# Output projection rebuilt as a half-depth seven-product scheme with weight sums formed by accumulating DMAs, plus pool, bank and span-planner changes around it

A Trainium2 kernel in Tile, reviewed for correctness before it was run.

## The reference

~~~python
import jax
import jax.numpy as jnp
from jax import lax
import numpy as np
D_MODEL = 1024
BATCH = 1
SEQ = 512
DEPTH = 2
A_HEADS = 4
A_KDIM = 128
A_VDIM = 128
A_CHUNK = 64
B_GROUPS = 4
B_GDIM = 128
B_CHUNK = 128
C_QHEADS = 8
C_KVHEADS = 2
C_HDIM = 64
C_WINDOW = 128
C_BLOCK = 128
ROPE_THETA = 500000.0
ROPE_DIM = C_HDIM // 4
N_BRANCH = 3
D_FF = 4 * D_MODEL
EPS = 1e-6
A_KW = A_HEADS * A_KDIM
A_VW = A_HEADS * A_VDIM
B_W = B_GROUPS * B_GDIM
C_QW = C_QHEADS * C_HDIM
C_KVW = C_KVHEADS * C_HDIM
BRANCH_W = A_VW
SPLIT_SIZES = (A_KW, A_VW, A_KW, A_KW, A_VW, B_W, B_W, C_QW, C_KVW, C_KVW, N_BRANCH * D_MODEL)
D_IN = sum(SPLIT_SIZES)
kernel_name = 'hybrid_hgrn2_gmlp_swa_encoder'
def rms_norm(x, w):
    xf = x.astype(jnp.float32)
    y = xf * lax.rsqrt(jnp.mean(xf * xf, axis=-1, keepdims=True) + EPS)
    return (y * w.astype(jnp.float32)).astype(x.dtype)
def layer_norm(x):
    xf = x.astype(jnp.float32)
    xc = xf - jnp.mean(xf, axis=-1, keepdims=True)
    return (xc * lax.rsqrt(jnp.mean(xc * xc, axis=-1, keepdims=True) + EPS)).astype(x.dtype)
def partial_rope(t, pos):
    half = ROPE_DIM // 2
    inv = ROPE_THETA ** (-jnp.arange(half, dtype=jnp.float32) * (2.0 / ROPE_DIM))
    ang = pos[:, None] * inv[None, :]
    cos = jnp.cos(ang)[None, :, None, :]
    sin = jnp.sin(ang)[None, :, None, :]
    tf = t[..., :ROPE_DIM].astype(jnp.float32)
    t1, t2 = tf[..., :half], tf[..., half:]
    rot = jnp.concatenate([t1 * cos - t2 * sin, t2 * cos + t1 * sin], axis=-1)
    return jnp.concatenate([rot.astype(t.dtype), t[..., ROPE_DIM:]], axis=-1)
def window_attention(q, k, v, sink):
    bsz, s_len = q.shape[0], q.shape[1]
    nb = s_len // C_BLOCK
    grp = C_QHEADS // C_KVHEADS
    qb = q.reshape(bsz, nb, C_BLOCK, C_KVHEADS, grp, C_HDIM)
    pad = ((0, 0), (C_BLOCK, C_BLOCK), (0, 0), (0, 0))
    def band(t):
        tp = jnp.pad(t, pad).reshape(bsz, nb + 2, C_BLOCK, C_KVHEADS, C_HDIM)
        return jnp.concatenate([tp[:, :-2], tp[:, 1:-1], tp[:, 2:]], axis=2)
    kb, vb = band(k), band(v)
    scores = jnp.einsum('bnqhgd,bnkhd->bnhgqk', qb, kb).astype(jnp.float32) * (C_HDIM ** -0.5)
    blk = jnp.arange(nb)[:, None, None]
    qpos = blk * C_BLOCK + jnp.arange(C_BLOCK)[None, :, None]
    kpos = (blk - 1) * C_BLOCK + jnp.arange(3 * C_BLOCK)[None, None, :]
    mask = (jnp.abs(qpos - kpos) <= C_WINDOW) & (kpos >= 0) & (kpos < s_len)
    scores = jnp.where(mask[None, :, None, None], scores, -jnp.inf)
    sink_l = sink.astype(jnp.float32).reshape(C_KVHEADS, grp)[None, None, :, :, None, None]
    m = jnp.maximum(jnp.max(scores, axis=-1, keepdims=True), sink_l)
    p = jnp.exp(scores - m)
    p = p / (jnp.sum(p, axis=-1, keepdims=True) + jnp.exp(sink_l - m))
    o = jnp.einsum('bnhgqk,bnkhd->bnqhgd', p.astype(v.dtype), vb)
    return o.reshape(bsz, s_len, C_QW)
def hgrn2_gate(z, lb):
    zf = z.astype(jnp.float32)
    log_f = jnp.logaddexp(jnp.log(lb), jnp.log1p(-lb) + jax.nn.log_sigmoid(zf))
    key = (1.0 - lb) * jax.nn.sigmoid(-zf)
    return log_f, key
def gated_linear_scan(q, k, v, log_f):
    n, s_len = q.shape[0], q.shape[1]
    nc = s_len // A_CHUNK
    def to_chunks(t):
        return t.reshape(n, nc, A_CHUNK, A_HEADS, t.shape[-1]).transpose(1, 0, 3, 2, 4)
    qc, kc, vc = to_chunks(q), to_chunks(k), to_chunks(v)
    bc = jnp.cumsum(to_chunks(log_f), axis=3)
    tri = jnp.tril(jnp.ones((A_CHUNK, A_CHUNK), dtype=bool))
    def step(state, inp):
        qt, kt, vt, bt = inp
        b_last = bt[:, :, -1:, :]
        o_inter = jnp.einsum('nhck,nhkv->nhcv', qt * jnp.exp(bt), state)
        diff = bt[:, :, :, None, :] - bt[:, :, None, :, :]
        decay = jnp.exp(jnp.where(tri[:, :, None], diff, -jnp.inf))
        attn = jnp.einsum('nhtk,nhsk,nhtsk->nhts', qt, kt, decay)
        o_intra = jnp.einsum('nhts,nhsv->nhtv', attn, vt)
        state = jnp.exp(b_last[:, :, 0, :])[..., None] * state + jnp.einsum(
            'nhsk,nhsv->nhkv', kt * jnp.exp(b_last - bt), vt)
        return state, o_inter + o_intra
    state0 = jnp.zeros((n, A_HEADS, A_KDIM, A_VDIM), jnp.float32)
    _, o = lax.scan(step, state0, (qc, kc, vc, bc))
    return o.transpose(1, 0, 3, 2, 4).reshape(n, s_len, A_HEADS, A_VDIM)
def hgrn2_bidirectional(q, i, zf_fwd, zf_bwd, lb):
    bsz, s_len = q.shape[0], q.shape[1]
    shp = (bsz, s_len, A_HEADS, A_KDIM)
    qf = q.astype(jnp.float32).reshape(shp)
    vf = i.astype(jnp.float32).reshape(bsz, s_len, A_HEADS, A_VDIM)
    lf_f, k_f = hgrn2_gate(zf_fwd.reshape(shp), lb[0])
    lf_b, k_b = hgrn2_gate(zf_bwd.reshape(shp), lb[1])
    def flip(t):
        return t[:, ::-1]
    o = gated_linear_scan(
        jnp.concatenate([qf, flip(qf)], axis=0),
        jnp.concatenate([k_f, flip(k_b)], axis=0),
        jnp.concatenate([vf, flip(vf)], axis=0),
        jnp.concatenate([lf_f, flip(lf_b)], axis=0))
    return o[:bsz] + flip(o[bsz:])
def spatial_gating(u, v, w_s, b_s):
    bsz, s_len = u.shape[0], u.shape[1]
    nb = s_len // B_CHUNK
    vn = layer_norm(v).reshape(bsz, nb, B_CHUNK, B_GROUPS, B_GDIM)
    mixed = jnp.einsum('bnpgc,gqp->bnqgc', vn, w_s) + b_s.T[None, None, :, :, None]
    return u * mixed.reshape(bsz, s_len, B_W)
def setup_inputs(seed: int = 0) -> dict:
    key = jax.random.key(seed)
    ks = jax.random.split(key, 14)
    f32 = jnp.float32
    def nrm(k, shape, scale):
        return jax.random.normal(k, shape, f32) * scale
    return {
        'x': nrm(ks[0], (BATCH, SEQ, D_MODEL), 1.0),
        'w_in': nrm(ks[1], (DEPTH, D_MODEL, D_IN), D_MODEL ** -0.5),
        'ln1': 1.0 + nrm(ks[2], (DEPTH, D_MODEL), 0.02),
        'lb_logits': nrm(ks[3], (DEPTH, 2, A_KW), 0.5),
        'a_norm': 1.0 + nrm(ks[4], (DEPTH, A_VDIM), 0.02),
        'w_s': nrm(ks[5], (DEPTH, B_GROUPS, B_CHUNK, B_CHUNK), B_CHUNK ** -0.5),
        'b_s': 1.0 + nrm(ks[6], (DEPTH, B_GROUPS, B_CHUNK), 0.1),
        'sink': nrm(ks[7], (DEPTH, C_QHEADS), 0.5),
        'w_br': nrm(ks[8], (DEPTH, N_BRANCH, BRANCH_W, D_MODEL), BRANCH_W ** -0.5),
        'w_out': nrm(ks[9], (DEPTH, D_MODEL, D_MODEL), D_MODEL ** -0.5),
        'ln2': 1.0 + nrm(ks[10], (DEPTH, D_MODEL), 0.02),
        'w_up': nrm(ks[11], (DEPTH, D_MODEL, D_FF), D_MODEL ** -0.5),
        'w_down': nrm(ks[12], (DEPTH, D_FF, D_MODEL), D_FF ** -0.5),
        'final_norm': 1.0 + nrm(ks[13], (D_MODEL,), 0.02),
    }
def reference(x, w_in, ln1, lb_logits, a_norm, w_s, b_s, sink, w_br, w_out, ln2, w_up, w_down, final_norm):
    bsz, s_len = x.shape[0], x.shape[1]
    pos = jnp.arange(s_len, dtype=jnp.float32)
    p = jax.nn.softmax(lb_logits.astype(jnp.float32), axis=0)
    cum = jnp.cumsum(p, axis=0)
    lower = (cum - cum[0:1]).reshape(DEPTH, 2, A_HEADS, A_KDIM)
    offsets = np.cumsum(SPLIT_SIZES)[:-1].tolist()
    for l in range(DEPTH):
        xn = rms_norm(x, ln1[l])
        z = xn @ w_in[l]
        a_q, a_i, a_ff, a_fb, a_g, b_u, b_v, c_q, c_k, c_v, gz = jnp.split(z, offsets, axis=-1)
        o_a = hgrn2_bidirectional(a_q, a_i, a_ff, a_fb, lower[l])
        y_a = (rms_norm(o_a, a_norm[l]) * jax.nn.silu(a_g.astype(jnp.float32).reshape(o_a.shape)))
        y_a = y_a.astype(x.dtype).reshape(bsz, s_len, A_VW)
        y_b = spatial_gating(jax.nn.gelu(b_u), jax.nn.gelu(b_v), w_s[l], b_s[l])
        qh = partial_rope(c_q.reshape(bsz, s_len, C_QHEADS, C_HDIM), pos)
        kh = partial_rope(c_k.reshape(bsz, s_len, C_KVHEADS, C_HDIM), pos)
        vh = c_v.reshape(bsz, s_len, C_KVHEADS, C_HDIM)
        y_c = window_attention(qh, kh, vh, sink[l])
        gates = jax.nn.sigmoid(gz.reshape(bsz, s_len, N_BRANCH, D_MODEL))
        merged = (gates[:, :, 0] * (y_a @ w_br[l, 0])
                  + gates[:, :, 1] * (y_b @ w_br[l, 1])
                  + gates[:, :, 2] * (y_c @ w_br[l, 2]))
        x = x + merged @ w_out[l]
        hn = rms_norm(x, ln2[l])
        x = x + jnp.square(jax.nn.relu(hn @ w_up[l])) @ w_down[l]
    return rms_norm(x, final_norm)
_drawn_inputs = setup_inputs
def setup_inputs(seed=0):
    import zlib
    import numpy as np
    out = dict(_drawn_inputs(seed))
    spreads = {}
    factors = {}
    for name, (base, spread) in spreads.items():
        noise = np.random.default_rng([zlib.crc32(name.encode()), seed]).standard_normal(out[name].shape)
        drawn = base * np.exp(spread * noise) if base else spread * noise
        out[name] = jnp.asarray(drawn.astype(out[name].dtype))
    for name, factor in factors.items():
        out[name] = (out[name] * factor).astype(out[name].dtype)
    return out
~~~

## The kernel before

This version passed the check below.

Parts that the change does not touch are left out, as marked.

~~~python
import contextlib
import math
import numpy as np
import concourse.bass as bass
from concourse import mybir
F32 = mybir.dt.float32
F32R = mybir.dt.float32r
U8 = mybir.dt.uint8
AF = mybir.ActivationFunctionType
ALU = mybir.AluOpType
P = 128
S = 512
D = 1024
KT = D // P
DEPTH = 2
NH = 4
EPS = 1e-6
CW = 1024
GA = 0.044715
GC = 0.7978845608028654
NEG = -3.0e38
LEVELS = [1, 2, 4, 8, 16, 32, 64]
A_Q, A_I, A_FF, A_FB, A_G, B_U, B_V = [i * 512 for i in range(7)]
C_Q, C_K, C_V, G_Z = 3584, 4096, 4224, 4352
def ap_of(t, off, dims):
    return bass.AP(tensor=t.tensor, offset=t.offset + off, ap=[t.ap[0]] + dims)
def _chunk_keys():
    res = []
    for l in range(DEPTH):
        res += [(l, "bu", i) for i in range(4)]
        res += [(l, "un", u, q, i) for u in range(3) for q in range(4) for i in range(2)]
        for h in range(NH):
            res += [(l, "f", h, 0), (l, "f", h, 1), (l, "q", h)]
        res += [(l, "ck"), (l, "cv")] + [(l, "cq", j) for j in range(4)]
        for d in range(KT):
            res += [(l, "gz", d)] + [(l, "yb", d // 2)] * (d % 2 == 0)
        res += [(l, "ag", h) for h in range(NH)]
        res += [(l, "y", br, fl, i) for br in (2, 0) for fl in range(2) for i in range(2)]
        res += [(l, "wo", fl, i) for fl in range(2) for i in range(4)]
        for qd in range(4):
            res += [(l, "up", qd, f) for f in range(8)]
            res += [(l, "dn", qd, q, i) for q in range(4) for i in range(2)]
    return res
CHUNK = {k: i for i, k in enumerate(_chunk_keys())}
LEAD = 20000.0
class Order:
    def __init__(self, tc):
        self.tc, self.slots, self.spans = tc, {}, []
        self.opened, self.closed, self.kept = {}, {}, []
    def insts(self):
        return self.tc.nc.cur_bb.bb.instructions
    def mark(self):
        return len(self.insts())
    def tile(self, p, shape, dt, tag, name, bufs=1):
        t = p.tile(shape, dt, tag=tag, bufs=bufs, name=name)
        self.slots[t.tensor.name if hasattr(t, "tensor") else t.name] = (id(p), tag), bufs
        return t
    def enter(self, p):
# ... lines 59 to 151 left out
    def plan(self, ops, a, b, rank, head, fed_at):
# ... lines 153 to 190 left out
        for n in sorted(seg, key=lambda n: -n.at):
# ... lines 192 to 197 left out
            dead[n.at] = min(d, nominal[n.at]) if n.eng == "PE" else d
        wait = {at: len(p) for at, p in pre.items()}
        est = {n.at: fed_at if any(a - 300 < p < a for p in n.pre) else 0.0 for n in seg}
        ready = {e: [] for e in ("PE", "DVE", "Activation", "Pool", "SP")}
        for n in seg:
            if not wait[n.at]:
                ready[n.eng].append(n.at)
        fed = {e: [n.at for n in seg if n.eng == e and any(ops[p].eng == "PE" for p in pre[n.at])] for e in ("DVE", "Activation")}
        free = dict.fromkeys(ready, 0.0)
        free["PE"] = head
        given = dict.fromkeys(chain, 0)
        left = {t: len([u for u in self.users[t] if u in inside]) for l in chain.values() for t in l}
        for t in self.slots:
            u = self.users.get(t)
            if u and u[0] < a <= u[-1] < b:
                left[t] = len([x for x in u if x in inside])
        gone = {}
        under = {}
        for key in chain:
            at = self.opened.get(key[0], 0)
            if at >= a:
                under[key] = [t for o in chain if a <= self.closed.get(o[0], 0) <= at for t in self.slots if self.slots[t][0] == o and t in left]
        start, line, late, serve = {}, {e: [] for e in ready}, head, 0.0
        end = {}
        stall = []
        def can(n):
            t, took = 0.0, {}
            for x in n.first:
                key, bufs = self.slots[x]
                k = took.get(key, 0)
                if given[key] + k != turn[x] or len(spare[key]) <= k:
                    return None
                t = max(t, sorted(spare[key])[k])
                if key in under and turn[x] < bufs:
                    if any(left[o] for o in under[key]):
                        return None
                    t = max([t] + [gone[o] for o in under[key] if o in gone])
                took[key] = k + 1
            return t
        def foresee(e, c, now):
            stop = now + ops[c].occ
            for d in fed[e]:
                if d in start or d == c:
                    continue
                miss = [p for p in pre[d] if p not in start]
                if not miss:
                    continue
                if any(ops[p].eng != "PE" for p in miss):
                    continue
                r = max([est[d]] + [nominal[p] + late + ops[p].occ + 215 for p in miss])
                if r >= stop:
                    break
                hurt = stop - max(r, dead[d] + late)
                if hurt > 30 and dead[c] + late > r + ops[d].occ + 30:
                    return r
            return None
        todo = len(seg)
        while todo:
# ... lines 256 to 314 left out
            for m in after[c]:
                wait[m] -= 1
                est[m] = max(est[m], s + n.occ if ops[m].eng == "PE" == e else end[c])
                if not wait[m]:
                    ready[ops[m].eng].append(m)
        return line, max(end.values()), sum(free["PE"] - nominal[n.at] - n.occ for n in pe[-1:]), stall, start
    def span(self, a, head=8000.0, fed_at=8000.0):
        self.spans.append((a, self.mark(), head, fed_at))
    def after(self, n, m):
        self.tc.add_manual_dep(n.inst, m.inst.name, mybir.DependencyInfo(
# ... lines 325 to 350 left out
def trunk(tc, xT, xt, ws, vec, fnb, bsb, snk, wst, rope, cmask, amask, ident, out):
# ... lines 352 to 354 left out
    def pool(**kw):
        p = tc.tile_pool(**kw)
        pools.append(p)
        return p.__enter__()
    plan = Order(tc)
    cst = pool(name="cst", bufs=1)
    sb = pool(name="sb", bufs=1)
    pad = pool(name="pad", bufs=1)
    ps = pool(name="ps", bufs=4, space=bass.MemoryType.PSUM)
    dram = pool(name="dram", bufs=1, space=bass.MemoryType.DRAM)
    SLOTS = {"x": 16, "l": 8, "l2": 4, "tv": 8, "z": 4, "rb": 1, "jk": 1,
             "xs": 16, "zt": 8,
             "yh": 8,
             "q": 2, "a": 8, "g": 2, "ch": 7,
             "yi": 16, "th": 8,
             "h": 18, "xm": 8, "dx": 4}
    HOME = {t: p for p, ts in {"G": ("xs", "zt"), "Y1": ("yh",), "br": ("q", "a", "g", "ch"), "Y2": ("yi", "th"), "mlp": ("h", "xm", "dx")}.items() for t in ts}
    part = {}
    BANKS = {"m": 2, "a": 2, "c": 2, "s": 2}
    WITHIN = (5, ("s", "m", "m", "s"), "wr"), (3, ("s", "m", "a", "s"), "wq")
    TURNED = {2: 'wr', 3: 'wq'}, {2: 'wr', 3: 'wq'}, {2: 'wr', 3: 'wq'}, {2: 'wr', 3: 'wq'}
    GROUPS = (("m", "m", "c", "c"), ("a", "a", "s", "s"))
    WR, WB, NZ, NSM, NQ = 2, 3, 2, 3, 9
    CTS = {2: 5, 3: 4}
    def nm(s):
        ctr[0] += 1
        return f"{s}_{ctr[0]}"
    def T(tag, name, dt=F32):
        where = part[HOME[tag]] if tag in HOME else sb
        return plan.tile(where, [P, S], dt, tag=tag, bufs=SLOTS[tag], name=nm(name))
    def begin(which):
        part[which] = pool(name=nm(which), bufs=1)
        plan.enter(part[which])
    def end(which):
        plan.leave(part[which])
        del part[which]
        pools.pop().__exit__(None, None, None)
    def Z2(name):
        return plan.tile(part["br"], [P, 2, S], F32, tag="z2", bufs=NZ, name=nm(name))
    def SM(tag, w):
        return plan.tile(pad, [P, w], F32, tag="sm_" + tag, bufs=4 if tag == "lb" else NSM, name=nm(tag))
    def CT(name, nb):
        return plan.tile(part["br"], [P, nb * P], F32, tag=f"ct{nb}", bufs=CTS[nb], name=nm(name))
    def PT(tag, name):
        return plan.tile(ps, [P, S], F32, tag="p_" + tag, bufs=BANKS[tag], name=nm(name))
    boost = [False]
    def hp():
        return tc.high_priority() if boost[0] else contextlib.nullcontext()
    class later:
# ... lines 404 to 410 left out
    def const(src, shape, dt=F32, name=None):
        t = cst.tile(shape, dt, name=name)
        nc.sync.dma_start(t, src)
        return t
    vec_t = cst.tile([P, 58], F32, name="vec_t")
    nc.scalar.dma_start(vec_t, vec)
    ones_t = cst.tile([P, 1], F32, name="ones_t")
    nc.vector.memset(ones_t, 1.0)
    onep_t = cst.tile([P, 1], F32, name="onep_t")
    nc.vector.memset(onep_t, 1.0)
    mhalf_t = cst.tile([P, 4], F32, name="mhalf_t")
    nc.vector.memset(mhalf_t, -0.5)
    pad_t = pad.tile([P, 40], F32, name="pad_t")
# ... lines 424 to 436 left out
    def wload(*key):
        if key in ready:
            return ready.pop(key)
        with hp():
            raw = plan.tile(sb, [P, CW], F32, tag="wr", bufs=WR, name=nm("wr"))
            nc.sync.dma_start(raw, ws[CHUNK[key]])
            return wsplit(raw)
    def uload(*key):
        raw = []
        for i in range(8):
            t = plan.tile(part["wq"], [P, CW], F32, tag="wq", bufs=NQ, name=nm("wq"))
# ... lines 448 to 451 left out
    def whl():
        return (plan.tile(sb, [P, CW], F32R, tag="wh", bufs=WB, name=nm("wh")),
                plan.tile(sb, [P, CW], F32R, tag="wl", bufs=WB, name=nm("wl")))
    def wsplit(raw):
        hi, lo = whl()
        nc.scalar.copy(hi, raw)
        nc.vector.tensor_tensor(lo, raw, hi.bitcast(F32), ALU.subtract)
        return hi, lo
    def mm3(pt, whi, wlo, xhi, xlo, first, last):
        nc.tensor.matmul(pt, whi, xhi, start=first, stop=False)
        nc.tensor.matmul(pt, whi, xlo, start=False, stop=False)
# ... lines 463 to 465 left out
    def proj_w(xs, name, w, koff=0, bank="m"):
# ... lines 467 to 471 left out
        return pt
    def proj_four(xs, name, *key, banks):
        pts = [PT(tag, name) for tag in banks]
        for i in range(4):
# ... lines 476 to 481 left out
        return pts
    def proj_tok(xs, name, key, group, mid=None):
        pts = [PT(tag, name) for tag in GROUPS[group]]
        nk = len(xs)
# ... lines 486 to 498 left out
        return pts
    def split(src, hi, lo, scale=None):
        if scale is None:
            nc.scalar.copy(hi, src)
# ... lines 503 to 536 left out
    def norm_sums(n, xrows):
# ... lines 538 to 540 left out
        n.rc = rstd_d(ss, 0, 4)
    def norm_tok(which, l, xr, homes):
        n = Norm()
        n.xs, n.xf = [None] * KT, [None] * KT
        n.ss = SM("ss8", 8)
        def add(t, fl):
            j = PT("m", "jk") if which == "ln1" else T("jk", "jk")
            nc.scalar.activation(j, xr[t][fl], AF.Square, scale=D ** -0.5, accum_out=n.ss[:, t * 2 + fl:t * 2 + fl + 1])
        def turn(fl, ts, banks="ss"):
            w = len(ts) * P
            c0 = ts[0] * P
            for d in range(4 * fl, 4 * fl + 4):
# ... lines 553 to 561 left out
                if which == "ln1":
                    nc.scalar.activation(xf, src, AF.Copy, scale=ln_ap(which, l, d))
                    split(xf, *parts)
                else:
                    split(src, *parts, ln_ap(which, l, d))
                    nc.scalar.activation(xf, src, AF.Copy, scale=ln_ap(which, l, d))
        def end():
            n.rc = rstd_d(n.ss, 0, 4)
        n.add, n.turn, n.end = add, turn, end
        return n
    def norm_rows(n):
        pt = bcast(n.rc)
        n.rb = T("rb", "rb")
        nc.scalar.copy(n.rb, pt)
    HT = 2 * P
    def two(pr, i):
        return tuple(x[:, i * HT:(i + 1) * HT] for x in pr)
    def left_first(new, u):
        p1 = T("l2", "sh", F32R).rearrange("p (a b) -> p a b", a=2)
        split(u[:, 0:HT], p1[:, 0], p1[:, 1])
        sb_ = plan.tile(part["wq"], [P, 2, HT], F32, tag="sf", bufs=2, name=nm("sf"))
        nc.vector.tensor_tensor(sb_[:, 0], u[:, 0:HT], u[:, HT:], ALU.subtract)
        return {1: (p1[:, 0], p1[:, 1]), "u": u, "s": sb_}
    def left_second(new, h, v, held=False):
        u, sb_ = h.pop("u"), h.pop("s")
        v_ = (new(), new())
        split(v, *v_)
        h.update({2: two(v_, 0), 4: two(v_, 1)})
        return left_sums(new, h, u, v, sb_, held)
    def left_sums(new, h, u, v, sb_=None, held=False):
        V = nc.vector
        a11, a21, a12, a22 = u[:, 0:HT], u[:, HT:], v[:, 0:HT], v[:, HT:]
        if sb_ is None:
            sb_ = plan.tile(part["wq"], [P, 2, HT], F32, tag="sf", bufs=2, name=nm("sf"))
            V.tensor_tensor(sb_[:, 0], a11, a21, ALU.subtract)
        sa = plan.tile(part["wq"], [P, 2, HT], F32, tag="sf", bufs=2, name=nm("sf"))
        V.tensor_tensor(sa[:, 0], a22, a21, ALU.subtract)
        V.scalar_tensor_tensor(sa[:, 1], sa[:, 0], -1.0, a11, ALU.mult, ALU.subtract)
        def first(new):
            a_ = (new(), new())
            split(sa.rearrange("p a b -> p (a b)"), *a_)
            h.update({5: two(a_, 0), 6: two(a_, 1)})
        def second(new):
            b_ = (new(), new())
            split(sb_.rearrange("p a b -> p (a b)"), *b_)
            h.update({7: two(b_, 0), 3: two(b_, 1)})
        if not held:
            first(new)
        V.scalar_tensor_tensor(sb_[:, 1], a12, -1.0, sa[:, 1], ALU.mult, ALU.subtract)
        if held:
            return first, second
        second(new)
    def behind(mark):
        return tc.issue_after(mark.ins) if mark else contextlib.nullcontext()
    def left_x(n, new, mark=None):
        res = []
        for k in range(4):
# ... lines 619 to 630 left out
    def seven(raw, hs, name, on, order=(1, 2, 6, 7, 5, 4, 3), between=None, apart=False, swap=False, inside=None):
        b11, t3, b22, b21 = raw
        V = nc.vector
        banks = {}
        use = {1: ("c", b11, "P1"), 2: ("m", b21, "P2"), 6: ("c", b11, "P16"), 7: ("a", t3, "P7"),
               5: ("c", t3, "P165"), 4: ("a", b21, "P74"), 3: ("c", b22, "P1653")}
        def mms(pt, p, k, xh, xl, hi, lo, c, start):
            t = slice(p * P, (p + 1) * P)
            nc.tensor.matmul(pt, xh[:, t], hi[:, c], start=start and k == 0, stop=False, skip_group_check=True)
            nc.tensor.matmul(pt, xl[:, t], hi[:, c], start=False, stop=False, skip_group_check=True)
            return nc.tensor.matmul(pt, xh[:, t], lo[:, c], start=False, stop=k == 3, skip_group_check=True)
        for n in order:
# ... lines 643 to 667 left out
            for p in range(2):
                if apart and n == order[-1]:
                    for k in range(4):
                        c = slice((k % 2) * S, (k % 2 + 1) * S)
                        mms(pts[p], p, k, *hs[k][n], *split_w[k // 2], c, start)
                with hp():
                    on(which, p, pts[p])
            if n == order[0] and between:
                between(end_)
    def down(qd, raw, hs, xr, r2, nr2, done, between, last, inside):
        V = nc.vector
        def on(which, p, pt):
            t, fl, sign = {"P1": (p, 0, 1), "P2": (p, 0, 1), "P16": (2 + p, 0, 1), "P7": (2 + p, 1, -1),
                           "P165": (2 + p, 1, -1), "P74": (2 + p, 0, 1), "P1653": (p, 1, -1)}[which]
            r = r2 if sign > 0 else nr2
            if qd < 3:
                z = T("dx", "dx")
                nc.scalar.activation(z, pt, AF.Copy, scale=r[:, t:t + 1])
                nc.gpsimd.dma_start(xr[t][fl], z, accum_op=ALU.add)
                return
            V.scalar_tensor_tensor(xr[t][fl], pt, r[:, t:t + 1], xr[t][fl], ALU.mult, ALU.add)
            if which in ("P2", "P165", "P74", "P1653"):
                done(t, fl)
        seven(raw, hs, "d", on, between=between, apart=last and qd == 3, inside=inside)
    def pair_load(key, where):
        raw = []
        for k in key:
            with hp():
                r = plan.tile(part["wq"], [P, CW], F32, tag="wq", bufs=NQ, name=nm("wq")) if where == "wq" else plan.tile(sb, [P, CW], F32, tag="wr", bufs=WR, name=nm("wr"))
                nc.sync.dma_start(r, ws[CHUNK[k]])
            raw.append(r)
        return raw
    def up_pair(r0, r1, hx, banks):
        V, A = nc.vector, nc.scalar
        lo_, hi_ = slice(0, S), slice(S, CW)
        with hp():
            w1 = wsplit(r0)
            V.tensor_tensor(r0[:, lo_], r0[:, lo_], r1[:, lo_], ALU.add)
            V.tensor_tensor(r1[:, lo_], r1[:, lo_], r1[:, hi_], ALU.add)
            w2 = whl()
            t2 = PT(banks[3], "t2")
            V.tensor_tensor(t2, r0[:, lo_], r1[:, hi_], ALU.add)
            split(t2, w2[0][:, lo_], w2[1][:, lo_])
            mark = V.tensor_tensor(r0[:, hi_], r0[:, hi_], t2, ALU.add)
        u, v = T("z", "u"), T("z", "u")
        pc, pm, pa = (PT(b, "us")[:, 0:HT] for b in banks[:3])
# ... lines 714 to 750 left out
    def lower_bounds():
        a, b = vec_t[:, 42:50], vec_t[:, 50:58]
        V = nc.vector
# ... lines 754 to 772 left out
        for i, src in enumerate((om, lb)):
# ... lines 774 to 777 left out
            r = cst.tile([P, 8], F32, name=f"lbr{i}")
            V.tensor_tensor(r, g, z, ALU.add)
            res.append(r)
        dl = cst.tile([P, 8], F32, name="lbd")
        V.tensor_tensor(dl, res[0], res[1], ALU.subtract)
        return res[0], res[1], dl
    def log(t, mark):
        if mark:
            with behind(mark):
                nc.scalar.preload_act_table_set("natural_log_exp_and_others")
        nc.scalar.activation(t, t, AF.Ln, bias=onep_t[:, 0:1])
    def a_gates(l, h, z2, lbs):
        ex = plan.tile(part["br"], [P, 4, S], F32, tag="ex", bufs=1, name=nm("ex"))
# ... lines 791 to 813 left out
    def a_head(l, h, ex, q, vt):
        H = P // 2
        at = plan.tile(part["br"], [P, 4, P], F32, tag="at", bufs=1, name=nm("at"))
        own = plan.tile(part["br"], [P, 4, H], F32, tag="own", bufs=1, name=nm("own"))
        def attn(pt, c, kk, qq, other=False):
            for st in range(4):
                for h_ in range(2):
# ... lines 821 to 827 left out
        X, R, Y, PP = 0, S, 2 * S, 3 * S
# ... lines 829 to 878 left out
        for dr, (ko, qo) in enumerate(((0, P), (P, 0))):
# ... lines 880 to 888 left out
            st_ = plan.tile(part["br"], [P, 3, P], F32, tag="st", bufs=2, name=nm("st"))
# ... lines 890 to 933 left out
    raw, hi, lo = plan.tile(sb, [P, CW], F32, tag="wr", bufs=WR, name=nm("wr")), *whl()
# ... lines 935 to 945 left out
    wb = plan.tile(part["G"], [P, CW], F32, tag="wb", name=nm("wb"))
    nc.sync.dma_start(wb, ws[CHUNK[(0, "bu", 3)]])
    ready[(0, "bu", 3)] = wsplit(wb)
    n1 = norm_feat(0, x0)
    unit0 = uload(0, "un", 0)
    for i in range(8):
        t = T("zt", "xt")
        nc.sync.dma_start(t, xt[:, i // 2, (i % 2) * S:(i % 2 + 1) * S])
        x0r.append(t)
    id_t = const(ident, [P, P], name="id_t")
    lbs = None
    xsrc = xt
    xspill = dram.tile([P, 4, D], F32, name="xspill")
    thd = dram.tile([P, 8, D], F32, name="thd")
    mgd = dram.tile([P, KT, S], F32, name="mgd")
    for l in range(DEPTH):
        xs = n1.xs
        def evac(pt, tag, name):
            t = T(tag, name)
            with hp():
                nc.vector.tensor_tensor(t, pt, n1.rb, ALU.mult)
            return t
        def a_ffb(h):
            z2 = Z2("z2")
            for d in range(2):
                pt = proj(xs, f'f{h}', l, 'f', h, d)
                with hp():
                    nc.vector.tensor_tensor(z2[:, d], pt, n1.rb, ALU.mult)
            return a_gates(l, h, z2, lbs)
        def gelu2(z):
            sq = T("jk", "gs")
            nc.scalar.activation(sq, z, AF.Square, scale=math.sqrt(GA))
            nc.vector.scalar_tensor_tensor(sq, sq, 1.0, z, ALU.add, ALU.mult)
            nc.scalar.activation(sq, sq, AF.Tanh, scale=GC)
# ... lines 980 to 1007 left out
        def on_tok(which, p, pt):
            A, V = nc.scalar, nc.vector
# ... lines 1010 to 1026 left out
            else:
                bv[p] = T("tv", "bv")
                A.activation(bv[p], pt, AF.Copy, scale=nlo)
        def rows_behind(mark):
            with behind(mark):
                norm_rows(n1)
        past, kept = [], []
        def on_gate(i):
# ... lines 1035 to 1037 left out
            def on(which, p, pt):
                A, V = nc.scalar, nc.vector
# ... lines 1040 to 1053 left out
        for u in range(3):
            nxt = uload(l, "un", u + 1) if u < 2 else None
            if u == 0:
                if l:
                    seven(raw, hx, "t", on_tok, (1, 7, 6, 2, 5, 4, 3), lambda mark: bu.extend(project_bu()), swap=(u + l) % 2)
                else:
                    seven(raw, hx, "t", on_tok, (1, 2, 6, 7, 5, 4, 3), swap=(u + l) % 2)
            else:
                seven(raw, hx, "g", on_gate(u - 1), between=None if l or u > 1 else rows_behind, swap=(u + l) % 2)
                if l == 0 and u == 1:
                    with behind(kept[0]):
                        for ts in (vt, bv):
                            for i, t in enumerate(ts):
                                nc.scalar.activation(t, t, AF.Copy, scale=rc[:, i:i + 1])
            if nxt:
                early_sums(nxt)
            raw = nxt
        if l:
            plan.span(from_, 30000.0, 26000.0)
        end("G")
        end("wq")
        begin("Y1")
        begin("br")
        if l == 0:
            amask_t = cst.tile([P, 6 * 64], U8, name="amask_t")
            am = T("a", "am")
            nc.sync.dma_start(am[:, 0:384], amask)
            nc.vector.tensor_copy(amask_t, am[:, 0:384])
            snk_t = const(bass.AP(tensor=snk.tensor, offset=snk.offset, ap=[[0, P], [1, 16]]), [P, 16], name="snk_t")
        cmask_t = plan.tile(part["br"], [P, 3 * P], F32, tag="cmask", bufs=1, name=nm("cmask"))
        nc.gpsimd.dma_start(cmask_t, cmask)
        wst_t, bsb_t, cos_t, sin_t = (T("l", n) for n in ("wst", "bsb", "cos", "sin"))
        nc.gpsimd.dma_start(wst_t, wst[l])
        nc.gpsimd.dma_start(bsb_t, bass.AP(tensor=bsb.tensor, offset=bsb.offset + l * 512, ap=[[0, P], [1, 512]]))
        nc.gpsimd.dma_start(cos_t, rope[:, 0])
        nc.gpsimd.dma_start(sin_t, rope[:, 1])
        oa = []
        if l == 0:
            lbs = lower_bounds()
        g0 = a_ffb(0)
        q0 = evac(proj(xs, "q", l, "q", 0), "q", "q")
        oa.append(a_head(l, 0, g0, q0, vt))
        for i in range(4):
            with behind(None if l else past[3]):
                if l == 0:
                    nc.vector.tensor_tensor(bu[i], bu[i], n1.rb, ALU.mult)
                gelu2(bu[i])
        for t in range(4):
# ... lines 1102 to 1107 left out
            nc.vector.tensor_scalar(rs, mv[:, 1:2], 4 * EPS, None, ALU.add)
            nc.gpsimd.tensor_tensor(rs, rs, mhalf_t[:, 0:1], ALU.pow)
            nc.vector.tensor_scalar(v, v, mv[:, 0:1], rs[:, 0:1], ALU.subtract, ALU.mult)
        yb = []
# ... lines 1112 to 1120 left out
        def y_split(ys, tag):
            res = []
            for y in ys:
                hi, lo = T(tag, "yh", F32R), T(tag, "yl", F32R)
                split(y, hi, lo)
                res.append((hi, lo))
            return res
        ys = y_split(yb, "yh")
        wbr = [None]
        def merge_b(d):
            z = evac(proj(xs, "gz", l, "gz", d), "z", "gz")
            with hp():
                nc.scalar.activation(z, z, AF.Tanh, scale=0.5)
            if d % 2 == 0:
                wbr[0] = wload(l, "yb", d // 2)
            yp = proj_w(ys, "yB", wbr[0], (d % 2) * 4)
            m = T("g", "mg")
            with hp():
                nc.vector.scalar_tensor_tensor(m, z, 1.0, yp, ALU.add, ALU.mult)
            nc.gpsimd.dma_start(mgd[:, d], m)
        sg = []
        def gate_a():
            z = evac(proj(xs, "ag", l, "ag", len(sg)), "l2", "ag")
            th = T("jk", "th")
            nc.scalar.activation(th, z, AF.Tanh, scale=0.5)
            nc.vector.scalar_tensor_tensor(z, th, 1.0, z, ALU.add, ALU.mult)
            sg.append(z)
        def rot(z):
            sh = T("g", "sh")
# ... lines 1150 to 1153 left out
            return z
        lo64, hi64 = slice(0, 64), slice(64, 128)
        ck = evac(proj(xs, "ck", l, "ck"), "ch", "ck")
        cvT = evac(proj(xs, "cv", l, "cv"), "ch", "cv")
# ... lines 1158 to 1266 left out
        with later(30000):
            for h in range(4):
                gate_a()
            ys = y_split(yc, "yh")
            mcs = []
            for fl in range(2):
                th = gates("ch", 0, fl)
                pts = proj_tok(ys, "yC", (l, "y", 2, fl), 0)
                mcs.append([T("x", "mC") for _ in range(4)])
                for t in range(4):
                    with hp():
                        nc.vector.scalar_tensor_tensor(mcs[fl][t], th[t], 1.0, pts[t], ALU.add, ALU.mult)
            tha = [gates("x", 1, fl) for fl in range(2)]
        from_ = plan.mark()
        ys = []
        for h in range(4):
            nc.vector.scalar_tensor_tensor(oa[h], oa[h], 0.5, sg[h], ALU.mult, ALU.mult)
            hi, lo = T("tv", "yh", F32R), T("l", "yl", F32R)
            split(oa[h], hi, lo)
            ys.append((hi, lo))
        end("br")
        begin("Y2")
        def turn_sum(fl):
            for d in range(4 * fl, 4 * fl + 4):
                pt = PT("s" if fl else "c", "mT")
                for t in range(4):
                    nc.tensor.transpose(pt[:, t * P:(t + 1) * P], mcs[fl][t][:, (d % 4) * P:(d % 4 + 1) * P], id_t)
                hi, lo = T("yi", "mgh", F32R), T("yi", "mgl", F32R)
                m = T("th", "mB")
                nc.gpsimd.dma_start(m, mgd[:, d])
                with hp():
                    nc.vector.tensor_tensor(m, m, pt, ALU.add)
                    split(m, hi, lo)
                ms[d] = (hi, lo)
        ms = [None] * KT
        for fl in range(2):
            th, mc = tha[fl], mcs[fl]
            pts = proj_tok(ys, "yA", (l, "y", 0, fl), fl)
            for t in range(4):
                with hp():
                    nc.vector.scalar_tensor_tensor(th[t], th[t], 1.0, pts[t], ALU.add, ALU.mult)
                    nc.vector.tensor_tensor(mc[t], mc[t], th[t], ALU.add)
            if fl == 0:
                turn_sum(0)
        xr = [[T("l", "xr"), T("l", "xr")] for _ in range(4)]
        for fl in range(2):
            for t in range(4):
                nc.gpsimd.dma_start(xr[t][fl], xsrc[:, t, fl * S:(fl + 1) * S])
        n2 = norm_tok("ln2", l, xr, ("z", "l2"))
        for fl in range(2):
            pts = proj_tok(ms, "wo", (l, "wo", fl), fl, None if fl else lambda: turn_sum(1))
            for t in range(4):
                with hp():
                    nc.vector.scalar_tensor_tensor(xr[t][fl], pts[t], 0.5, xr[t][fl], ALU.mult, ALU.add)
                    n2.add(t, fl)
            with hp():
                n2.turn(fl, range(4), "sa" if fl else "cc")
        with hp():
            n2.end()
        r2 = SM("r2", 4)
        nc.vector.tensor_tensor(r2, n2.rc, n2.rc, ALU.mult)
        nr2 = SM("r2", 4)
        nc.vector.tensor_scalar(nr2, r2, -1.0, None, ALU.mult)
        end("Y2")
        end("Y1")
        begin("wq")
        begin("mlp")
        last = l + 1 == DEPTH
        n1 = norm_tok("ln1", l + 1, xr, ("z", "l"))
        nx = [0]
        def new_x():
            nx[0] += 1
            return T("tv" if nx[0] > 8 else "xm", "xs", F32R)
        hx = left_x(n2, new_x)
        fn_t = []
        def finish(ts):
            n = len(ts)
            rc = rstd_d(n1.ss, ts[0], n)
            for i, t in enumerate(ts):
                e = int(t > 1)
                nc.scalar.activation(xr[t][e], xr[t][e], AF.Copy, scale=rc[:, i:i + 1])
                nc.vector.scalar_tensor_tensor(xr[t][1 - e], xr[t][1 - e], rc[:, i:i + 1], fn_t[1 - e], ALU.mult, ALU.mult)
                for fl in range(2):
                    q = nc.gpsimd if t > 1 else nc.sync if fl else nc.scalar
                    q.dma_start(out[:, t, fl * S:(fl + 1) * S], xr[t][fl])
        def done(t, fl):
# ... lines 1353 to 1367 left out
        for qd in range(4):
# ... lines 1369 to 1372 left out
            early = {j: pair_load(keys(qd, j), "wq") for j, w in TURNED[qd].items() if w == "wq"}
            def lefts(us, mark, held=False):
                if us[0] is None:
                    return
# ... lines 1377 to 1380 left out
            for j in range(4):
# ... lines 1382 to 1397 left out
                if j == 1:
                    early_sums(raw, l, 'dn', qd)
            rest = lefts(waiting, None, True)
            def between(mark):
                for part_ in rest:
                    with hp():
                        part_(lambda: T("l2", "sh", F32R))
            if qd == 3:
                if last:
                    for fl in range(2):
                        fn_t.append(T("z", "fn"))
                        nc.sync.dma_start(fn_t[fl], bass.AP(tensor=fnb.tensor, offset=fnb.offset + fl * S, ap=[[0, P], [1, S]]))
                else:
                    nxt = uload(l + 1, "un", 0)
            inside = {}
            def turned_in(j, banks, home):
                def run():
                    r = pair_load(keys(qd + 1, j), home)
                    ahead.append(up_pair(*r, hx, banks))
                return run
            if qd < 3:
                for j, (n, banks, home) in enumerate(WITHIN):
                    inside[n] = turned_in(j, banks, home)
            down(qd, raw, hs, xr, r2, nr2, done, between, last, inside)
        if not last:
            with hp():
                n1.end()
            raw = nxt
        if last:
            plan.span(from_, 30000.0, 26000.0)
        else:
            end("mlp")
            begin("G")
            early_sums(raw)
        xsrc = xspill
    plan.apply()
    for p in reversed(pools):
        p.__exit__(None, None, None)
def _chunks(w_in, w_br, w_out, w_up, w_down):
    def tproj(w, cols):
        return w[:, cols].reshape(KT, P, P).transpose(1, 0, 2).reshape(P, CW)
    def rows(w, r, cols):
        return w[r:r + 2 * P, cols].reshape(2, P, S).transpose(1, 0, 2).reshape(P, CW)
    def col(base, i):
        return np.arange(base + i * P, base + (i + 1) * P)
    qcols = [np.concatenate([np.arange(C_Q + j * 64, C_Q + j * 64 + 64), np.arange(C_Q + (4 + j) * 64, C_Q + (4 + j) * 64 + 64)]) for j in range(4)]
    crows = np.concatenate([q - C_Q for q in qcols])
    quads = ((0, 0), (0, 1), (1, 1), (1, 0))
    def make(l, kind, *a):
        wi = w_in[l]
# ... lines 1448 to 1454 left out
        if kind == "f":
            return tproj(wi, col((A_FF, A_FB)[a[1]], a[0]))
        if kind == "q":
            return tproj(wi, col(A_Q, a[0]))
        if kind == "ck":
            return tproj(wi, col(C_K, 0))
        if kind == "cv":
            return tproj(wi, col(C_V, 0))
        if kind == "cq":
            return tproj(wi, qcols[a[0]])
        if kind == "ag":
            return tproj(wi, col(A_G, a[0]))
        if kind == "gz":
            return tproj(wi, col(G_Z + D, a[0]))
        if kind == "yb":
            return w_br[l][1][:, a[0] * 2 * P:(a[0] + 1) * 2 * P].reshape(4, P, 2, P).transpose(1, 2, 0, 3).reshape(P, CW)
        if kind == "y":
            br, fl, i = a
            w = w_br[l][br]
            return rows(w[crows] if br == 2 else w, i * 2 * P, np.arange(fl * S, (fl + 1) * S))
        if kind == "wo":
            return rows(w_out[l], a[1] * 2 * P, np.arange(a[0] * S, (a[0] + 1) * S))
        if kind == "up":
            qd, f = a
            return tproj(w_up[l], col(qd * D, f // 2 + 4 * (f % 2)))
        qd, q, i = a
        kh, fh = quads[q]
        return rows(w_down[l], qd * D + kh * S + i * 2 * P, np.arange(fh * S, (fh + 1) * S))
    return np.stack([make(*k) for k in _chunk_keys()])
def _host(x, w_in, ln1, lb_logits, a_norm, w_s, b_s, sink, w_br, w_out, ln2, w_up, w_down, final_norm):
    a = {}
    a["xT"] = np.ascontiguousarray(x[0].T.reshape(KT, P, S).transpose(1, 0, 2))
    a["xt"] = np.ascontiguousarray(x[0].reshape(4, P, D).transpose(1, 0, 2))
    a["ws"] = _chunks(w_in, w_br, w_out, w_up, w_down)
    a["fnb"] = final_norm.reshape(1, D)
    a["vec"] = np.concatenate([
# ... lines 1491 to 1493 left out
    a["snk"] = np.ascontiguousarray(sink.reshape(2, 2, 4).transpose(0, 2, 1).reshape(1, 16))
    a["wst"] = np.ascontiguousarray(w_s.transpose(0, 3, 1, 2)).reshape(DEPTH, P, S)
    f = np.float32
    inv = np.power(f(500000.0), -np.arange(8, dtype=f) * f(2.0 / 16)).astype(f)
# ... lines 1498 to 1518 left out
_NAMES = ["xT", "xt", "ws", "vec", "fnb", "bsb", "snk", "wst", "rope", "cmask", "amask", "ident"]
def kernel(**inputs):
# ... lines 1521 to 1526 left out
    for name in _NAMES:
        v = np.ascontiguousarray(host[name])
        arrays[f"in_{name}_dram"] = v
        args.append(nc.dram_tensor(f"in_{name}_dram", v.shape, mybir.dt.from_np(v.dtype), kind="ExternalInput").ap())
    args.append(nc.dram_tensor("out_0_dram", (P, 4, D), F32, kind="ExternalOutput").ap())
# ... lines 1532 to 1537 left out
~~~

## The change

The first four K tiles of `merged @ w_out` move to the seven-product block scheme that the MLP down projection already uses; the last four K tiles stay direct and, for fl=0, add into banks still open from the block products. The four summed weight blocks are formed ahead of time in DRAM by accumulating DMAs issued behind the `mgd` stores. Pool `Y1` now closes before `Y2` opens, so `Y2` has room for the extra operands. The span planner starts earlier and counts every tile of a closed pool as lying under a new one.

~~~diff
--- before.py
+++ after.py
@@ -35,9 +35,9 @@
         for d in range(KT):
             res += [(l, "gz", d)] + [(l, "yb", d // 2)] * (d % 2 == 0)
         res += [(l, "ag", h) for h in range(NH)]
         res += [(l, "y", br, fl, i) for br in (2, 0) for fl in range(2) for i in range(2)]
-        res += [(l, "wo", fl, i) for fl in range(2) for i in range(4)]
+        res += [(l, "ws", q) for q in range(4)] + [(l, "wo", fl, i) for fl in range(2) for i in range(2)]
         for qd in range(4):
             res += [(l, "up", qd, f) for f in range(8)]
             res += [(l, "dn", qd, q, i) for q in range(4) for i in range(2)]
     return res
@@ -215,9 +215,11 @@
         under = {}
         for key in chain:
             at = self.opened.get(key[0], 0)
             if at >= a:
-                under[key] = [t for o in chain if a <= self.closed.get(o[0], 0) <= at for t in self.slots if self.slots[t][0] == o and t in left]
+                shut = {o for o, c in self.closed.items() if a <= c <= at}
+                under[key] = [t for t in self.slots if self.slots[t][0][0] in shut and t in self.users]
+                gone.update({t: before.get(self.users[t][-1], 0.0) for t in under[key] if self.users[t][-1] < a})
         start, line, late, serve = {}, {e: [] for e in ready}, head, 0.0
         end = {}
         stall = []
         def can(n):
@@ -228,9 +230,9 @@
                 if given[key] + k != turn[x] or len(spare[key]) <= k:
                     return None
                 t = max(t, sorted(spare[key])[k])
                 if key in under and turn[x] < bufs:
-                    if any(left[o] for o in under[key]):
+                    if any(left.get(o) for o in under[key]):
                         return None
                     t = max([t] + [gone[o] for o in under[key] if o in gone])
                 took[key] = k + 1
             return t
@@ -365,16 +367,17 @@
     SLOTS = {"x": 16, "l": 8, "l2": 4, "tv": 8, "z": 4, "rb": 1, "jk": 1,
              "xs": 16, "zt": 8,
              "yh": 8,
              "q": 2, "a": 8, "g": 2, "ch": 7,
-             "yi": 16, "th": 8,
+             "yi": 20, "th": 8,
              "h": 18, "xm": 8, "dx": 4}
     HOME = {t: p for p, ts in {"G": ("xs", "zt"), "Y1": ("yh",), "br": ("q", "a", "g", "ch"), "Y2": ("yi", "th"), "mlp": ("h", "xm", "dx")}.items() for t in ts}
     part = {}
     BANKS = {"m": 2, "a": 2, "c": 2, "s": 2}
     WITHIN = (5, ("s", "m", "m", "s"), "wr"), (3, ("s", "m", "a", "s"), "wq")
     TURNED = {2: 'wr', 3: 'wq'}, {2: 'wr', 3: 'wq'}, {2: 'wr', 3: 'wq'}, {2: 'wr', 3: 'wq'}
     GROUPS = (("m", "m", "c", "c"), ("a", "a", "s", "s"))
+    BYDMA, EARLY, ORDER, WZ = (1, 6, 7, 5), (), (1, 2, 6, 7, 0, 5, 4, 3), 5
     WR, WB, NZ, NSM, NQ = 2, 3, 2, 3, 9
     CTS = {2: 5, 3: 4}
     def nm(s):
         ctr[0] += 1
@@ -575,12 +578,14 @@
         nc.scalar.copy(n.rb, pt)
     HT = 2 * P
     def two(pr, i):
         return tuple(x[:, i * HT:(i + 1) * HT] for x in pr)
+    def SF():
+        return plan.tile(part["wq" if "wq" in part else "Y2"], [P, 2, HT], F32, tag="sf", bufs=2 if "wq" in part else 4, name=nm("sf"))
     def left_first(new, u):
         p1 = T("l2", "sh", F32R).rearrange("p (a b) -> p a b", a=2)
         split(u[:, 0:HT], p1[:, 0], p1[:, 1])
-        sb_ = plan.tile(part["wq"], [P, 2, HT], F32, tag="sf", bufs=2, name=nm("sf"))
+        sb_ = SF()
         nc.vector.tensor_tensor(sb_[:, 0], u[:, 0:HT], u[:, HT:], ALU.subtract)
         return {1: (p1[:, 0], p1[:, 1]), "u": u, "s": sb_}
     def left_second(new, h, v, held=False):
         u, sb_ = h.pop("u"), h.pop("s")
@@ -591,11 +596,11 @@
     def left_sums(new, h, u, v, sb_=None, held=False):
         V = nc.vector
         a11, a21, a12, a22 = u[:, 0:HT], u[:, HT:], v[:, 0:HT], v[:, HT:]
         if sb_ is None:
-            sb_ = plan.tile(part["wq"], [P, 2, HT], F32, tag="sf", bufs=2, name=nm("sf"))
+            sb_ = SF()
             V.tensor_tensor(sb_[:, 0], a11, a21, ALU.subtract)
-        sa = plan.tile(part["wq"], [P, 2, HT], F32, tag="sf", bufs=2, name=nm("sf"))
+        sa = SF()
         V.tensor_tensor(sa[:, 0], a22, a21, ALU.subtract)
         V.scalar_tensor_tensor(sa[:, 1], sa[:, 0], -1.0, a11, ALU.mult, ALU.subtract)
         def first(new):
             a_ = (new(), new())
@@ -688,8 +693,62 @@
             V.scalar_tensor_tensor(xr[t][fl], pt, r[:, t:t + 1], xr[t][fl], ALU.mult, ALU.add)
             if which in ("P2", "P165", "P74", "P1653"):
                 done(t, fl)
         seven(raw, hs, "d", on, between=between, apart=last and qd == 3, inside=inside)
+    SUMS = {7: (1, 2), 5: (0, 1), 6: (0, 1, 2), 4: (0, 1, 3, 2)}
+    def sums_ahead(l):
+        todo = [(n, r, q[r]) for r in range(4) for n, q in SUMS.items() if r < len(q)]
+        def some(mark, count):
+            with behind(mark):
+                for n, r, q in todo[:count]:
+                    nc.gpsimd.dma_start(wsd[l][:, n - 4], ws[CHUNK[l, "ws", q]], accum_op=ALU.add if r else ALU.bypass)
+            del todo[:count]
+        return some
+    def project_out(l, halves, ms, xr, n2, mid):
+        quad = {1: 0, 2: 3, 3: 2}
+        tag = {1: "c", 6: "c", 5: "c", 3: "c", 2: "m", 7: "a", 4: "a"}
+        banks = {}
+        def weights(src):
+            raw = plan.tile(part["Y2"], [P, CW], F32, tag="wz", bufs=WZ, name=nm("wz"))
+            nc.sync.dma_start(raw, src)
+            return wsplit(raw)
+        def mms(pt, t, xs, w, first, last):
+            for k2 in range(2):
+                xh, xl = xs[k2]
+                c = slice(k2 * S, (k2 + 1) * S)
+                nc.tensor.matmul(pt, xh[:, t], w[0][:, c], start=first and k2 == 0, stop=False, skip_group_check=True)
+                nc.tensor.matmul(pt, xl[:, t], w[0][:, c], start=False, stop=False, skip_group_check=True)
+                nc.tensor.matmul(pt, xh[:, t], w[1][:, c], start=False, stop=last and k2 == 1, skip_group_check=True)
+        def add(t, fl, sign, pt, by_dma=False):
+            if by_dma:
+                z = plan.tile(part["Y2"], [P, S], F32, tag="wx", bufs=4, name=nm("wx"))
+                nc.scalar.activation(z, pt, AF.Copy, scale=0.5 * sign)
+                nc.gpsimd.dma_start(xr[t][fl], z, accum_op=ALU.add)
+            else:
+                nc.vector.scalar_tensor_tensor(xr[t][fl], pt, 0.5 * sign, xr[t][fl], ALU.mult, ALU.add)
+        for n in ORDER:
+            if n == 0:
+                mid()
+                continue
+            if n in (1, 2, 7):
+                banks[tag[n]] = [PT(tag[n], "wo") for _ in range(2)]
+            w = weights(ws[CHUNK[l, "ws", quad[n]]] if n in quad else wsd[l][:, n - 4])
+            for p in range(2):
+                pt = banks[tag[n]][p]
+                mms(pt, slice(p * P, (p + 1) * P), [h[n] for h, u in halves], w, n in (1, 2, 7), n not in (2, 4))
+                if n not in (2, 4):
+                    t, fl, sign = {1: (p, 0, 1), 6: (2 + p, 0, 1), 7: (2 + p, 1, -1), 5: (2 + p, 1, -1), 3: (p, 1, -1)}[n]
+                    add(t, fl, sign, pt, n in BYDMA)
+        for fl in range(2):
+            pts = [PT(b, "wo") for b in "sscc"] if fl else banks["m"] + banks["a"]
+            for i in range(2):
+                w = weights(ws[CHUNK[l, "wo", fl, i]])
+                for t in range(4):
+                    mms(pts[t], slice(t * P, (t + 1) * P), ms[2 * i:2 * i + 2], w, fl == 1 and i == 0, i == 1)
+            for t in range(4):
+                add(t, fl, 1, pts[t])
+                n2.add(t, fl)
+            n2.turn(fl, range(4), "sa" if fl else "ma")
     def pair_load(key, where):
         raw = []
         for k in key:
             with hp():
@@ -954,8 +1013,9 @@
         x0r.append(t)
     id_t = const(ident, [P, P], name="id_t")
     lbs = None
     xsrc = xt
+    wsd = [dram.tile([P, 4, CW], F32, name=f"wsd{i}") for i in range(DEPTH)]
     xspill = dram.tile([P, 4, D], F32, name="xspill")
     thd = dram.tile([P, 8, D], F32, name="thd")
     mgd = dram.tile([P, KT, S], F32, name="mgd")
     for l in range(DEPTH):
@@ -1068,9 +1128,9 @@
             if nxt:
                 early_sums(nxt)
             raw = nxt
         if l:
-            plan.span(from_, 30000.0, 26000.0)
+            plan.span(from_, 24000.0, 20000.0)
         end("G")
         end("wq")
         begin("Y1")
         begin("br")
@@ -1086,8 +1146,9 @@
         nc.gpsimd.dma_start(wst_t, wst[l])
         nc.gpsimd.dma_start(bsb_t, bass.AP(tensor=bsb.tensor, offset=bsb.offset + l * 512, ap=[[0, P], [1, 512]]))
         nc.gpsimd.dma_start(cos_t, rope[:, 0])
         nc.gpsimd.dma_start(sin_t, rope[:, 1])
+        some = sums_ahead(l)
         oa = []
         if l == 0:
             lbs = lower_bounds()
         g0 = a_ffb(0)
@@ -1136,9 +1197,9 @@
             yp = proj_w(ys, "yB", wbr[0], (d % 2) * 4)
             m = T("g", "mg")
             with hp():
                 nc.vector.scalar_tensor_tensor(m, z, 1.0, yp, ALU.add, ALU.mult)
-            nc.gpsimd.dma_start(mgd[:, d], m)
+            some(nc.gpsimd.dma_start(mgd[:, d], m), 2)
         sg = []
         def gate_a():
             z = evac(proj(xs, "ag", l, "ag", len(sg)), "l2", "ag")
             th = T("jk", "th")
@@ -1275,31 +1336,41 @@
                 mcs.append([T("x", "mC") for _ in range(4)])
                 for t in range(4):
                     with hp():
                         nc.vector.scalar_tensor_tensor(mcs[fl][t], th[t], 1.0, pts[t], ALU.add, ALU.mult)
+            from_ = plan.mark()
             tha = [gates("x", 1, fl) for fl in range(2)]
-        from_ = plan.mark()
         ys = []
         for h in range(4):
             nc.vector.scalar_tensor_tensor(oa[h], oa[h], 0.5, sg[h], ALU.mult, ALU.mult)
             hi, lo = T("tv", "yh", F32R), T("l", "yl", F32R)
             split(oa[h], hi, lo)
             ys.append((hi, lo))
         end("br")
+        end("Y1")
         begin("Y2")
         def turn_sum(fl):
             for d in range(4 * fl, 4 * fl + 4):
                 pt = PT("s" if fl else "c", "mT")
                 for t in range(4):
                     nc.tensor.transpose(pt[:, t * P:(t + 1) * P], mcs[fl][t][:, (d % 4) * P:(d % 4 + 1) * P], id_t)
-                hi, lo = T("yi", "mgh", F32R), T("yi", "mgl", F32R)
                 m = T("th", "mB")
-                nc.gpsimd.dma_start(m, mgd[:, d])
+                if fl in EARLY:
+                    nc.scalar.copy(m, pt)
+                    nc.gpsimd.dma_start(m, mgd[:, d], accum_op=ALU.add)
+                else:
+                    nc.gpsimd.dma_start(m, mgd[:, d])
                 with hp():
-                    nc.vector.tensor_tensor(m, m, pt, ALU.add)
-                    split(m, hi, lo)
-                ms[d] = (hi, lo)
-        ms = [None] * KT
+                    if fl not in EARLY:
+                        nc.vector.tensor_tensor(m, m, pt, ALU.add)
+                    if fl:
+                        ms.append((T("yi", "mgh", F32R), T("yi", "mgl", F32R)))
+                        split(m, *ms[-1])
+                    elif d < 2:
+                        halves.append((left_first(None, m), m))
+                    else:
+                        left_second(lambda: T("yi", "mg", F32R), halves[d - 2][0], m)
+        ms, halves = [], []
         for fl in range(2):
             th, mc = tha[fl], mcs[fl]
             pts = proj_tok(ys, "yA", (l, "y", 0, fl), fl)
             for t in range(4):
@@ -1312,24 +1383,16 @@
         for fl in range(2):
             for t in range(4):
                 nc.gpsimd.dma_start(xr[t][fl], xsrc[:, t, fl * S:(fl + 1) * S])
         n2 = norm_tok("ln2", l, xr, ("z", "l2"))
-        for fl in range(2):
-            pts = proj_tok(ms, "wo", (l, "wo", fl), fl, None if fl else lambda: turn_sum(1))
-            for t in range(4):
-                with hp():
-                    nc.vector.scalar_tensor_tensor(xr[t][fl], pts[t], 0.5, xr[t][fl], ALU.mult, ALU.add)
-                    n2.add(t, fl)
-            with hp():
-                n2.turn(fl, range(4), "sa" if fl else "cc")
+        project_out(l, halves, ms, xr, n2, lambda: turn_sum(1))
         with hp():
             n2.end()
         r2 = SM("r2", 4)
         nc.vector.tensor_tensor(r2, n2.rc, n2.rc, ALU.mult)
         nr2 = SM("r2", 4)
         nc.vector.tensor_scalar(nr2, r2, -1.0, None, ALU.mult)
         end("Y2")
-        end("Y1")
         begin("wq")
         begin("mlp")
         last = l + 1 == DEPTH
         n1 = norm_tok("ln1", l + 1, xr, ("z", "l"))
@@ -1423,9 +1486,9 @@
             with hp():
                 n1.end()
             raw = nxt
         if last:
-            plan.span(from_, 30000.0, 26000.0)
+            plan.span(from_, 24000.0, 20000.0)
         else:
             end("mlp")
             begin("G")
             early_sums(raw)
@@ -1471,10 +1534,13 @@
         if kind == "y":
             br, fl, i = a
             w = w_br[l][br]
             return rows(w[crows] if br == 2 else w, i * 2 * P, np.arange(fl * S, (fl + 1) * S))
+        if kind == "ws":
+            kh, fh = quads[a[0]]
+            return rows(w_out[l], 2 * kh * P, np.arange(fh * S, (fh + 1) * S))
         if kind == "wo":
-            return rows(w_out[l], a[1] * 2 * P, np.arange(a[0] * S, (a[0] + 1) * S))
+            return rows(w_out[l], (4 + a[1] * 2) * P, np.arange(a[0] * S, (a[0] + 1) * S))
         if kind == "up":
             qd, f = a
             return tproj(w_up[l], col(qd * D, f // 2 + 4 * (f % 2)))
         qd, q, i = a
~~~

## The check

The check is the build for the chip, then a run in the instruction-level simulator with its race detector on. The run must end, and the outputs must be finite and agree with the reference within bounds. The ways it can end:

A. it passes
B. a data race: two accesses to the same memory (SBUF, PSUM or DRAM) that nothing orders, a PSUM bank conflict among them
C. a semaphore race: a wait that different increments can meet, or an increment or clear that is not ordered with a wait and can change what the wait sees
D. deadlock or hang: instructions wait on each other for ever, whether the build finds the cycle, the simulator stops, or the run times out
E. NaN or inf turns up in an output or on the way
F. wrong values: finite, but they differ from the reference by more than the check allows
G. a read of memory that was never written or still holds another tile's data, or an access out of bounds
H. the build refuses the kernel: no space, an operand or instruction that the hardware rules do not allow, or a check of the builder such as low-precision accumulation
I. the chip stops the program with an error

## The review, before the run

**Algebra.** `left_sums` gives h5 = a22−a21, h6 = a21−a22−a11, h7 = a11−a21 and h3 = a11+a22−a12−a21. `SUMS` with `quads` (0=B11, 1=B12, 2=B22, 3=B21) gives 7: B12+B22, 5: B11+B12, 6: B11+B12+B22 and 4: all four. This is Winograd's form with A12, A22, B12 and B21 negated.
- C11 = P1+P2
- C21 = (P1+P6)+(P7+P4)
- C12 = −(P1+P6+P5+P3)
- C22 = −P7−(P1+P6+P5)

The map `{1: (p,0,1), 6: (2+p,0,1), 7: (2+p,1,-1), 5: (2+p,1,-1), 3: (p,1,-1)}` matches. P2 stays in `m` (t = 0,1) and P7+P4 in `a` (t = 2,3), so `banks["m"] + banks["a"]` is the correct `pts` order for fl=0. Every path applies 0.5.

**Layout.** "ws" takes rows `2 * kh * P`, and "wo" takes rows 512 and 768. Halves pair d=0 with 2 and 1 with 3, which agrees with k2 inside `rows`. The chunk count is unchanged (4+4 for 8), and `wsd[l][:, n - 4]` covers n = 4..7.

**PSUM.** `start` is set only for n in (1,2,7) and for fl=1, i=0. By the PSUM page of the Trainium skill, a matmul without the first flag adds where the bit is set, so 6, 5, 3, 4 and the direct fl=0 products extend their banks. Each tile owns a whole bank, so the transposes clear nothing of theirs. `seven` already reads a bank and then accumulates on. In trace order:
- `c` is free after `turn_sum(0)`, held from P1 to P1653, then reused by "sscc".
- `s` is free for `turn_sum(1)` after yA.
- `m` and `a` are free for `n2.turn(0, "ma")` after the fl=0 adds.

**Slots.**
- `yi`: 2 halves × 6 + 4 × 2 = 20 of 20.
- `sf` in `Y2`: 4 of 4.
- `th`: 8 of 8.
- `wz` and `wx` rotate, each tile consumed at once.
- `l2`: `sg` is dead before the two `sh` tiles, and those die after product 1, long before `n2.turn`.

**Space.** `Y2` = 40+16+20+8+8 = 92 KiB per partition. `wq` plus `mlp` already needs 36+4+36+16+8 = 100 KiB over the same base, so it fits.

**Pool order.** `end("br")` then `end("Y1")` is last-in-first-out. No `yh` tile is touched afterwards, because the new `ys` live in `tv` and `l`. `SF()` picks `Y2` only while `wq` is closed.

**DRAM sums.** There are 4+4+2+1 = 11 transfers, and eight `merge_b` calls give 16 places, so all are issued. Round 0 uses `ALU.bypass` and writes each whole slice, so no add meets unwritten memory. Successive adds to one slice and the later `nc.sync.dma_start(raw, src)` are accesses to one tracked tile. The DMA page of the Trainium skill gives accumulation to the GpSimd queue, which is used here, and speaks of accumulates in HBM as well as SBUF. The two layers have distinct names, as the `const` tiles do.

**xr accumulates.** Load, DMA adds for 1, 6, 7 and 5, the vector add for 3, the final add, then `n2.add`: all touch the same tracked tile, the pattern `down` already relies on for quarters 0 to 2. `mid()` fills `ms` before `ms[2 * i:2 * i + 2]` is sliced.

**Numerics.** The hi/lo split and the block scheme are the ones that pass in the MLP, here over only half of K.

**Least trust: the planner edit.** `before.get(...)` depends on a name defined in the omitted lines. The per-engine order it emits must stay feasible for slots. The new `under` is a superset of the old one. Crossing tiles were already counted in `left`, and tiles finished before the span get a time in `gone`. The model therefore only becomes stricter, and the trace order itself is feasible for every tag counted above. Second in doubt is DRAM-to-DRAM accumulation, which the shown code did not use before.

A 77%, B 3%, C 1%, D 7%, E 1%, F 4%, G 2%, H 4%, I 1%.

Forecast: A.

## The result

The version passed the check. It also gave the right result on a Trainium2 chip.

## Which parts matter

Each of these was run through the same check:

- the change without its part at lines 1072 to 1140 (from `plan.span(from_, 30000.0, 26000.0)`) of the kernel before: produced NaN or inf ("NonfiniteError: wsd0_215 has 131072 nan elements, 100%")

## Why

The one run with a part left out decides the first point. Without the region that holds `some = sums_ahead(l)` and `some(nc.gpsimd.dma_start(mgd[:, d], m), 2)`, the check stopped with "NonfiniteError: wsd0_215 has 131072 nan elements, 100%". That count is 128 × 1024, one `[P, CW]` slice. So the products do read `wsd[l][:, n - 4]`, and those DMAs are its only writers. The left-out region also holds the first `plan.span` figure, so the run says nothing separate about that.

**Weight sums.** `SUMS` gives 4+4+2+1 = 11 transfers, and eight `merge_b` calls give 16 places. The sorting by round `r` puts every first write ahead of every add: `accum_op=ALU.add if r else ALU.bypass`. By the DMA page of the Trainium skill, nothing holds the bytes between an accumulate's read and its write, so each add needs the earlier DMA's completion. `wsd[l]` is a pool tile, so the waits come from its tracked accesses. The race detector accepted them, and the later load by `nc.sync.dma_start(raw, src)` too. A count of 1 instead of 2 would have issued only eight transfers and left sums 6 and 4 short of terms: finite but wrong (not run). `ALU.add` in round 0 would have added to unwritten memory (not run).

**Signs and blocks.** The left sums with `SUMS` give these results, where P6 = (a21−a22−a11)(B11+B12+B22):
- P1+P6+P7+P4 has coefficient a21 on B11, a22 on B21 and 0 on B12 and B22.
- −P7−(P1+P6+P5) leaves a21·B12 + a22·B22.
- −(P1+P6+P5+P3) leaves a11·B12 + a12·B22.

The signs in `add` agree. One wrong quad or sign would give finite wrong values (not run).

**Open banks.** Product 6 must add to P1, and 5 and 3 to that sum, all in `c`. The start argument `n in (1, 2, 7)` keeps the bits set there. In the direct part, `fl == 1 and i == 0` lets fl=0 add to P2 in `m` and P7+P4 in `a`, in the order `banks["m"] + banks["a"]`. Starting product 6 afresh would lose P1 from three output blocks (not run). A `[P, S]` fp32 tile fills one bank, so the transposes of `mid()` in `s` cannot clear these bits.

**Slots.** `mid()` runs before products 5, 4 and 3. The twelve `yi` tiles of the two halves are then still needed, and `ms` adds eight: 20, the new figure. With the old 16, the third `ms` pair would have had to wait for products that come later in the code; whether a schedule would still be found is not shown.

**Pool reuse.** `Y1` now closes before `Y2` opens, and the planner now lists every used tile of every pool shut between the span's start and the new pool's opening. Tiles last used before the span get a time through `before.get`. The build found an order, so the plan is feasible. No run isolates this edit, the move of `from_` or the new span figures, so whether each is needed remains open.

## On a chip

A simulator pass leaves open whether the accumulating DMAs into DRAM are truly separated in time, since a write that lands inside another's read-modify-write is lost, and whether rounding stays in bounds on the real engines. Here the version also gave the right result on a Trainium2 chip, which supports both points for that run without proving them for every timing.

## The review in hindsight

The forecast was right. It was carried by working the places out with numbers: eleven transfers against sixteen places, twenty `yi` tiles against twenty slots, the bank contents in product order, and the four output blocks. The run without the `some` calls shows that nothing else had filled the slice it reported. The pass, in a simulator that fills unwritten memory with NaN, bears out the reliance on "Round 0 uses `ALU.bypass` and writes each whole slice".

One step was weaker than it reads. "The model therefore only becomes stricter" argues that a new pool's tile is not placed too early, but does not by itself show that the planner is never left with nothing to issue. The review closes that side only with the feasibility of the trace order, while the planner's main loop lies in omitted lines. It did name this edit as the place of least trust and put its largest failing share on D.

## What to carry to other kernels

When a sum is built in DRAM by accumulating DMAs, count the transfers against the places that issue them, check that the first write to each slice is a plain one covering all of it, and find what makes each add wait for the one before. When block products share an open PSUM bank, write down which products the bank holds at each read, which matmuls carry the start flag, and expand the block algebra once with the actual operand and quadrant tables. When a helper that prepares data is called from elsewhere, check that the calls are there: here their absence left a whole slice unwritten.
